# A change to a kernel

A Trainium2 kernel in Tile. Each change is traced through the code before it is run; then its result is given, and at the end why.

## The inputs

From the reference program:

~~~python
D_MODEL = 1024
BATCH = 1
SEQ = 512
DEPTH = 1
CHUNK = 64
Q_BLOCK = 128
N_MEM = 256
EPS = 1e-6
GLA_HEADS = 4
GLA_DK = D_MODEL // 16
GLA_DV = D_MODEL // 8
GLA_LOWRANK = 16
GLA_TAU = 16.0
FOX_HEADS = 8
FOX_DH = D_MODEL // 16
MEM_HEADS = 4
MEM_DH = D_MODEL // 8
D_FF = 4 * D_MODEL
N_BRANCH = 3
GLA_K = GLA_HEADS * GLA_DK
GLA_V = GLA_HEADS * GLA_DV
FOX_W = FOX_HEADS * FOX_DH
MEM_W = MEM_HEADS * MEM_DH
PROJ_SIZES = (GLA_K, GLA_K, GLA_V, GLA_V, GLA_LOWRANK, FOX_W, FOX_W, FOX_W, FOX_HEADS, MEM_W, N_BRANCH * D_MODEL)
D_IN = 2 * GLA_K + 2 * GLA_V + GLA_LOWRANK + 3 * FOX_W + FOX_HEADS + MEM_W + N_BRANCH * D_MODEL
kernel_name = "hybrid_gla_fox_memory_gated_block"
_drawn_inputs = setup_inputs
def setup_inputs(seed: int = 0) -> dict:
    key = jax.random.key(seed)
    ks = jax.random.split(key, 20)
    f32 = jnp.float32
    def nrm(k, shape, fan_in):
        return jax.random.normal(k, shape, f32) * (fan_in ** -0.5)
    def gain(k, shape):
        return 1.0 + 0.02 * jax.random.normal(k, shape, f32)
    L = DEPTH
    return {
        "x": jax.random.normal(ks[0], (BATCH, SEQ, D_MODEL), f32),
        "mem": jax.random.normal(ks[1], (BATCH, N_MEM, D_MODEL), f32),
        "g_mix": gain(ks[2], (L, D_MODEL)),
        "w_in": nrm(ks[3], (L, D_MODEL, D_IN), D_MODEL),
        "w_alpha_up": nrm(ks[4], (L, GLA_LOWRANK, GLA_K), GLA_LOWRANK),
        "b_alpha": 0.02 * jax.random.normal(ks[5], (L, GLA_K), f32),
        "b_forget": jax.random.uniform(ks[6], (L, FOX_HEADS), f32, 1.0, 5.0),
        "g_gla_head": gain(ks[7], (L, GLA_HEADS, GLA_DV)),
        "g_mem": gain(ks[8], (L, D_MODEL)),
        "w_mem_kv": nrm(ks[9], (L, D_MODEL, 2 * MEM_W), D_MODEL),
        "w_gla_o": nrm(ks[10], (L, GLA_V, D_MODEL), GLA_V),
        "w_fox_o": nrm(ks[11], (L, FOX_W, D_MODEL), FOX_W),
        "w_mem_o": nrm(ks[12], (L, MEM_W, D_MODEL), MEM_W),
        "w_out": nrm(ks[13], (L, D_MODEL, D_MODEL), D_MODEL),
        "g_ffn": gain(ks[14], (L, D_MODEL)),
        "w_ff1": nrm(ks[15], (L, D_MODEL, D_FF), D_MODEL),
        "w_ff2": nrm(ks[16], (L, D_FF, D_MODEL), D_FF),
        "g_final": gain(ks[17], (D_MODEL,)),
    }
def setup_inputs(seed=0):
    import zlib
    import numpy as np
    out = dict(_drawn_inputs(seed))
    spreads = {}
    factors = {'g_mix': 3.76,
     'b_alpha': 8.0,
     'g_gla_head': 23.076,
     'g_mem': 8.0,
     'g_ffn': 11.998,
     'g_final': 8.231}
    for name, (base, spread) in spreads.items():
        noise = np.random.default_rng([zlib.crc32(name.encode()), seed]).standard_normal(out[name].shape)
        drawn = base * np.exp(spread * noise) if base else spread * noise
        out[name] = __import__('jax').numpy.asarray(drawn.astype(out[name].dtype))
    for name, factor in factors.items():
        out[name] = (out[name] * factor).astype(out[name].dtype)
    return out
~~~

## The kernel

This version passes the check below. Parts that the changes do not touch are left out, as marked.

~~~python
from contextlib import ExitStack, contextmanager
from functools import partial
from itertools import chain, islice
import concourse.bass as bass
import concourse.tile as tile
from concourse import mybir
from concourse._compat import with_exitstack
F32 = mybir.dt.float32
F32R = mybir.dt.float32r
U8 = mybir.dt.uint8
BF16 = mybir.dt.bfloat16
AF = mybir.ActivationFunctionType
ALU = mybir.AluOpType
AX = mybir.AxisListType
P = 128
D = 1024
S = 512
M = 256
KT = D // P
NT = S // P
# ... lines 21 to 49 left out
def hybrid_block(ctx, tc, chunks, wst, memT, xT, xN, gffn, gfin, wup, cst, out):
    nc = tc.nc
    PSUM = bass.MemoryType.PSUM
    index = {c: i for i, c in enumerate(chunks)}
    uid = [0]
    def nm(s):
        uid[0] += 1
        return f"{s}_{uid[0]}"
    cp = ctx.enter_context(tc.tile_pool(name="const", bufs=1))
    wp = ctx.enter_context(tc.tile_pool(name="weights", bufs=3))
    pmm = ctx.enter_context(tc.tile_pool(name="pmm", bufs=4, space=PSUM))
    pa = ctx.enter_context(tc.tile_pool(name="pa", bufs=4, space=PSUM))
    dram = ctx.enter_context(tc.tile_pool(name="dram", bufs=1, space=bass.MemoryType.DRAM))
    def pool(name, side=None, bufs=1):
        return tc.tile_pool(name=name, bufs=bufs, side=side, reuse_waits="tile")
    def mmt(shape=None):
        return pmm.tile(shape or [P, 512], F32, tag="mm", name=nm("mm"))
    def at_(shape=None):
        return pa.tile(shape or [P, 512], F32, tag="a", name=nm("a"))
    def f(ap):
        return ap.bitcast(F32)
    cst_s = cp.tile([P, 6 * P], F32, name="cst_s")
    ones = cp.tile([P, P], F32, name="ones")
    mhalf = cp.tile([P, 8], F32, name="mhalf")
    cols_s = cp.tile([P, 24], F32, name="cols_s")
    msk_s = cp.tile([P, 2, P], U8, name="msk_s")
    wup_s = cp.tile([P, 264], F32R, name="wup_s")
    ident, tri, mids = (cst_s[:, i * P:(i + 1) * P] for i in range(3))
    cmask = cst_s[:, 5 * P:]
    gmix, ghead = cols_s[:, 0:8], cols_s[:, 16:20]
    def small(pool_, n, tag, name=None, bufs=1):
        return pool_.tile([P, LINE], F32, tag=tag, name=name or nm(tag), bufs=bufs)[:, :n]
    tsum = {(n, q): dram.tile([2 if 0 < q < 4 else 1, P, 1024], F32, name=f"T{n}_{q}") for q in range(5) for n in (1, 2, 3, 4)}
    def sum_ops():
        for n, src, add in ((1, "11", 0), (3, "12", 0), (1, "12", 1), (3, "22", 1), (2, 1, 0), (2, "22", 1), (4, 2, 0), (4, "21", 1)):
            for q in (0, 4, 1, 2, 3):
                i = index["F", q % 4, 0 if q else 1, src] if isinstance(src, str) else None
                yield tsum[n, q], tsum[src, q] if i is None else wst[i:i + (2 if 0 < q < 4 else 1)], add
    sums = [islice(sum_ops(), *x) for x in ((35,), (35, None))]
    late_on, merged, chunk_n, cast_now, low_now, hold = [], [None], [0], [None], [None], [None]
    def next_sum(after):
# ... lines 91 to 97 stand in the diff
                else:
                    d = nc.gpsimd.dma_start(to, src)
            tc.add_manual_dep(d.ins, after.name, mybir.DependencyInfo(mybir.DependencyClass.Sync, mybir.DependencyReason.DATA),
                              reason="pace")
    @contextmanager
    def in_order(*others):
        engines = (mybir.EngineType.DVE, mybir.EngineType.Activation, mybir.EngineType.SP, *others)
        traced = nc.cur_bb.bb.instructions
        last, behind = traced[-1], {}
        yield
        for i in traced[next(k for k in reversed(range(len(traced))) if traced[k] is last) + 1:]:
            if i.engine in engines:
                if i.engine in behind:
                    tc.add_manual_dep(i, behind[i.engine].name, mybir.DependencyInfo(
                        mybir.DependencyClass.NoSync, mybir.DependencyReason.DATA), reason="order")
                behind[i.engine] = i
    def load_w(key, eng=None):
        i = index[key]
        raw = wp.tile([P, 1024], F32, tag="raw", name=nm("raw"))
        (eng or nc.sync).dma_start(raw, wst[i])
        return raw
    def split_w(raw):
        hi = wp.tile([P, 1024], F32R, tag="hi", name=nm("whi"))
        lo = wp.tile([P, 1024], F32R, tag="lo", name=nm("wlo"))
        with tc.issue_after(hold[0]) if hold[0] is not None else ExitStack():
            cast = nc.scalar.copy(hi, raw)
        low_now[0] = nc.vector.tensor_tensor(lo, raw, f(hi), op=ALU.subtract).ins
        cast_now[0] = cast.ins
        next_sum(cast.ins)
        return hi, lo
    def get_w(key):
        return split_w(load_w(key))
    def mm3(ps, lh, ll, rh, rl, start, stop, on=False):
        nc.tensor.matmul(ps, lh, rh, start=start, stop=False, skip_group_check=on)
        nc.tensor.matmul(ps, lh, rl, start=False, stop=False, skip_group_check=on)
        nc.tensor.matmul(ps, ll, rh, start=False, stop=stop, skip_group_check=on)
    def gT(key, rhi, rlo, evac, n=S):
        hi, lo = (t.rearrange("p (k c) -> p k c", k=KT) for t in (get_w(key) if isinstance(key[0], str) else key))
        ps = mmt()
        for k in range(KT):
            mm3(ps[:, :n], hi[:, k, :], lo[:, k, :], rhi[:, k, :], rlo[:, k, :], k == 0, k == KT - 1)
            if k == KT - 1:
                evac(ps)
            yield
    def gN(keys, lhs, nt, mk, evac, tail=1, get=None):
# ... lines 143 to 145 left out
        for js in steps:
            ws = {j: [t.rearrange("p (k c) -> p k c", k=2) for t in (get or get_w)(keys[j])] for j in js}
            for t in range(nt):
                for j in js:
                    for kk in range(2):
                        k = 2 * j + kk
                        a, b = lhs(k, slice(t * P, (t + 1) * P))
                        mm3(pss[t], a, b, ws[j][0][:, kk, :], ws[j][1][:, kk, :], k == 0, k == 2 * n - 1)
                        if k == 2 * n - 1:
                            evac(t, pss[t])
# ... lines 156 to 160 left out
    def weave(steps, units, *gens, shares=None):
# ... lines 162 to 164 left out
        for i, st in enumerate(steps):
            st()
            due = units * sum(shares[:i + 1]) // sum(shares)
            while done < due and next(fill, fill) is not fill:
# ... lines 169 to 172 left out
    def split(hi, lo, src):
        nc.scalar.copy(hi, src)
        return nc.vector.tensor_tensor(lo, src, f(hi), op=ALU.subtract).ins
# ... lines 176 to 192 left out
    uhl = up.tile([P, 2, KT, S], F32R, tag="uhl", name="uhl")
# ... lines 194 to 198 left out
    gkT = [gp.tile([P, S], F32, name=f"gkT{j}") for j in range(2)]
    gqT = [gp.tile([P, S], F32, name=f"gqT{j}") for j in range(2)]
    gv = gp.tile([P, NT, 512], F32, name="gv")
    sg = [gp.tile([P, S], F32, name=f"sg{j}") for j in range(4)]
    ofh = [ofp.tile([P, S], F32R, name=f"ofh{j}") for j in range(4)]
    ofl = [ofp.tile([P, S], F32R, name=f"ofl{j}") for j in range(4)]
# ... lines 205 to 208 left out
    with pool("front") as fp:
# ... lines 210 to 213 left out
        xt = fp.tile([P, KT, S], F32, name="xt")
        pre = {}
        def lead(key, loads=1, parts=1, after=(None, None, None)):
# ... lines 217 to 219 left out
            for i in range(loads):
                sl = slice(i * 1024 // loads, (i + 1) * 1024 // loads)
                with behind(after[0]):
                    d = nc.sync.dma_start(raw[:, sl], wst[index[key]][:, sl]).ins
            for i in range(parts):
                sl = slice(i * 1024 // parts, (i + 1) * 1024 // parts)
                with behind(after[1]):
                    a = nc.scalar.copy(hi[:, sl], raw[:, sl]).ins
                with behind(after[2]):
                    v = nc.vector.tensor_tensor(lo[:, sl], raw[:, sl], f(hi[:, sl]), op=ALU.subtract).ins
                after = yield d, a, v
        def behind(ins):
            return tc.issue_after(ins) if ins is not None else ExitStack()
# ... lines 233 to 241 left out
        def mem_load(eng, j, end=0, after=None):
            n = 2 * M
            at = j and j * P * n + P * 24
            with behind(after):
                return eng.dma_start(mem_s[:, (3 - j) * n:(4 - j) * n + end],
                                     memT[at:at + P * (n + end)].rearrange("(p c) -> p c", p=P)).ins
        mem_load(nc.scalar, 0, 24)
        d = mem_load(nc.scalar, 1)
        with tc.issue_after(d):
            act = nc.scalar.activation(warm, warm, AF.Exp).ins
        vec, load = None, None
        for j in range(4):
            parts = None
            if j > 1:
                load = mem_load(nc.sync, j, after=load)
            for k in (2 * j, 2 * j + 1):
                with behind(act):
                    act = nc.scalar.mul(mxh[:, k, :], memr[:, KT - 1 - k, :], gmem[:, k:k + 1]).ins
                with behind(vec):
                    vec = nc.vector.scalar_tensor_tensor(mxl[:, k, :], memr[:, KT - 1 - k, :], gmem[:, k:k + 1], f(mxh[:, k, :]),
                                                         op0=ALU.mult, op1=ALU.subtract).ins
                if parts is None:
                    parts = lead(chunks[j], 1 if j else 2, 2, (load, act, vec))
                    load, act, vec = next(parts)
                else:
                    _, act, vec = parts.send((None, act, vec))
# ... lines 268 to 272 left out
        next(lead(chunks[4], after=(load, act, vec)))
# ... lines 274 to 276 left out
        def x_square(j):
            sq = fp.tile([P, 2, S], F32, tag="xsq", name=nm("xsq"), bufs=3)
# ... lines 279 to 282 left out
            sqs.append(sq)
# ... lines 284 to 351 left out
        run(islice(mv, 8))
        low = lead_w(chunks[7], vraws[1])
# ... lines 354 to 357 left out
        power = nc.gpsimd.tensor_tensor(rx, ms, mhalf[:, :NT], op=ALU.pow).ins
        tc.add_manual_dep(low().ins, power.name, mybir.DependencyInfo(mybir.DependencyClass.Sync, mybir.DependencyReason.DATA),
                          reason="rest")
        k_copies(range(4))
        run(islice(mv, 2))
# ... lines 363 to 389 left out
        run(islice(mv, 4))
# ... lines 391 to 419 left out
    with pool("fox") as xp:
        gaT = xp.tile([P, S], F32R, tag="oT", name="gaT")
        def ga_evac(ps):
            hold[0] = nc.scalar.activation(gaT, ps, AF.Identity, bias=cols_s[:, 20:21]).ins
            nc.vector.tensor_tensor(gaT[64:96], ps[64:96], f(gaT[64:96]), op=ALU.subtract)
        def proj(c, evac):
            return gT(("T", "w_in", c), uhi, ulo, evac)
# ... lines 427 to 436 left out
        def decay_logs():
# ... lines 438 to 444 left out
            e = nc.scalar.activation(ab, ab, AF.Exp, scale=-1.0).ins
            with tc.issue_after(e):
                for t in range(NT):
                    e = nc.scalar.activation(sg[t][:, :256], sg[t][:, :256], AF.Exp, scale=-1.0).ins
            with tc.issue_after(e):
                e = nc.scalar.activation(ab, ab, AF.Ln, bias=1.0).ins
# ... lines 451 to 481 left out
        def fox_pair(j):
            QK[j] = [xp.tile([P, S], F32R, tag=g, name=nm(g), bufs=2) for g in ("Qh", "Ql", "Kh", "Kl")]
            qh, ql, kh, kl = QK[j]
            def q_evac(ps):
                nc.scalar.mul(qh, ps, 0.125)
                pend.append(lambda: nc.vector.scalar_tensor_tensor(ql, ps, 0.125, f(qh), op0=ALU.mult, op1=ALU.subtract))
            def k_evac(ps):
                nc.scalar.copy(kh, ps)
                pend.append(lambda: nc.vector.tensor_tensor(kl, ps, f(kh), op=ALU.subtract))
# ... lines 491 to 493 left out
        def first_pair():
            evacs = fox_pair(0)
            ws = [[x.rearrange("p (k c) -> p k c", k=KT) for x in pre[chunks[n]]] for n in (8, 9)]
            pss = [mmt() for _ in range(2)]
            for k in range(KT):
                for u in (uhi, ulo):
                    if k == 0:
                        run(islice(mv, 1))
                    for w, ps in zip(ws, pss):
# ... lines 503 to 509 left out
            for w, ps, evac in zip(ws, pss, evacs):
                for k in range(KT):
                    nc.tensor.matmul(ps, w[1][:, k, :], uhi[:, k, :], start=False, stop=k == KT - 1)
                evac(ps)
        pend = []
        def low_parts(after=None):
            with tc.issue_after(after) if after is not None else ExitStack():
                for op in pend:
                    op()
            pend.clear()
        live, rows = {}, {}
# ... lines 521 to 579 left out
        def fox_values(h):
# ... lines 581 to 589 left out
            th = xp.tile([P, S], F32, tag="th", name=nm("th"))
            nc.scalar.copy(th[a], po[b])
            if e == 0:
                live["o"] = xp.tile([P, S], F32, tag="oT", name=nm("oT"))
            oT = live["o"]
            nc.vector.tensor_tensor(oT[a], po[a], th[a], op=ALU.add)
# ... lines 596 to 603 left out
        def v_chunks(c, evac):
            return gN([("N", "w_in", 2 * j, c) for j in range(4)], of(uhi, ulo), NT, mmt, evac)
# ... lines 606 to 609 left out
        run(islice(fv, 16))
        decay_sums()
        run(islice(fv, 4))
# ... lines 613 to 615 left out
        run(islice(fv, 5))
# ... lines 617 to 633 left out
        steps.append((V_, 7, 0))
# ... lines 635 to 639 left out
    mp = mst.enter_context(pool("merge", side="right"))
    acc = [mp.tile([P, D], F32, name=f"acc{t}") for t in range(NT)]
    ogp = mst.enter_context(pool("ogla", side="right"))
    xsp = mst.enter_context(pool("sums", side="right"))
    omst = ExitStack()
    omp = omst.enter_context(pool("omem", side="right"))
    omt = [omp.tile([P, 2, S], F32R, tag=f"om{j}", name=f"om{j}") for j in range(4)]
# ... lines 647 to 649 left out
    def outputs(wo, oh, ol, to):
        for c in range(2):
            ws = [[x.rearrange("p (k c) -> p k c", k=2) for x in get_w(("N", wo, 2 * j, 512 * c))] for j in range(2)]
            for t in range(NT):
                ps = mmt()
                sl = slice(t * P, t * P + P)
                for k in range(4):
                    mm3(ps, oh[k][:, sl], ol[k][:, sl], ws[k // 2][0][:, k % 2, :], ws[k // 2][1][:, k % 2, :], k == 0, k == 3)
                    if k == 3:
                        nc.scalar.copy(half_of(to[t], c), ps)
                    yield
    def gla_g(j, pool_, tag):
        def evac(ps):
            tt = pool_.tile([P, S], F32, tag=tag, name=nm("tt"))
            nc.scalar.activation(tt, ps, AF.Tanh, scale=0.5)
            nc.vector.scalar_tensor_tensor(sg[j], tt, 1.0, ps, op0=ALU.add, op1=ALU.mult)
            nc.vector.tensor_scalar(sg[j], sg[j], ghead[:, j:j + 1], 0.5, op0=ALU.mult, op1=ALU.mult)
        return proj(OFF["gg"] + P * j, evac)
# ... lines 668 to 678 left out
    with pool("mematt") as ap:
        sc = float(P) ** -0.5
        st = {}
        def mem_q(h):
            def evac(ps):
                st["q", h] = [ap.tile([P, S], F32R, tag=g, name=nm(g), bufs=2) for g in ("qh", "ql")]
                split(*st["q", h], ps)
            return proj(OFF["mq"] + P * h, evac)
# ... lines 687 to 709 left out
        def mem_turn(h):
            Pm = st["p", h]
            ph, pl = st["t", h] = [ap.tile([P, 2, S], F32R, tag=g, name=nm(g), bufs=1) for g in ("ph", "pl")]
# ... lines 713 to 728 left out
        weave([partial(fn, i) for fn, i, _ in steps], 48, gla_g(0, mp, "th"), gla_g(1, mp, "th"),
# ... lines 730 to 734 left out
    ogt = [ogp.tile([P, 2, S], F32R, tag=f"og{j}", name=f"og{j}") for j in range(4)]
# ... lines 736 to 740 left out
    with pool("gla") as lp:
# ... lines 742 to 744 left out
        def decays(j):
# ... lines 746 to 759 left out
            kn = lp.tile([P, S], F32, tag="kn", name=nm("kn"))
            kp = lp.tile([P, S], F32, tag="kp", name=nm("kp"))
            kn_ins = nc.vector.tensor_tensor(kn, gkT[j], en, op=ALU.mult).ins
            with tc.issue_after(kn_ins):
                qp, qn = (lp.tile([P, S], F32, tag=g, name=nm(g), bufs=2) for g in ("qpos", "qneg"))
# ... lines 765 to 827 left out
        def gla_turn(h):
# ... lines 829 to 832 left out
            og = lp.tile([P, S], F32, tag="og", name=nm("og"))
# ... lines 834 to 836 left out
        def gate_ready(n):
            ready.append(get_w(gate_key("gate_fox", 1, n)))
        def u_left(n, x):
            to = [omp.tile([P, 1024], F32R, tag=f"om{j}", name=nm("s")) for j in ((0, 1) if n == 1 else (2, 3))]
            lefts[n] = [t.rearrange("p (k t) -> p k t", k=4) for t in to]
# ... lines 842 to 848 left out
            (decays, (0,), 13), (key_turn, (0,), 5), (gla_scores, (0,), 2), (decays, (1,), 9), (key_turn, (1,), 4),
            (gla_values, (0,), 3), (gla_scores, (1,), 5), (gla_turn, (0,), 0), (gla_turn, (1,), 4), (gla_values, (1,), 10),
            (u_lefts, (), 0), (gate_ready, (0,), 0), (gla_turn, (2,), 6), (gate_ready, (1,), 0), (gla_turn, (3,), 0))
        weave([partial(fn, *a) for fn, a, _ in steps], 64, gla_k(1), gla_q(1),
              outputs("w_mem_o", omh, oml, ymem), gla_g(2, lp, "og"), gla_g(3, lp, "og"), shares=[n for *_, n in steps])
    gst.close()
    hp = ctx.enter_context(pool("h"))
    def h_tile(t, name):
        return hp.tile([P, D], F32, tag=f"h{t}", name=nm(name))
    hss = small(hp, 2 * NT, "hss").rearrange("p (t c) -> p t c", c=2)
    def sumsq(sq, src, t, c, n):
        nc.scalar.activation(sq, src[:, 512 * c:512 * c + 512], AF.Square, accum_out=hss[:, t, n:n + 1])
        if n == 0:
            nc.vector.tensor_scalar(hss[:, t, 0:1], hss[:, t, 0:1], 1.0 / D, EPS, op0=ALU.mult, op1=ALU.add)
    def rms_tile(pool_, t):
        ms = pool_.tile([P, 1], F32, tag="ms", name=nm("ms"), bufs=2)
        r = pool_.tile([P, 1], F32, tag="rr", name=nm("rr"), bufs=2)
        nc.vector.tensor_scalar(ms, hss[:, t, 1:2], 1.0 / D, hss[:, t, 0:1], op0=ALU.mult, op1=ALU.add)
        nc.gpsimd.tensor_tensor(r, ms, mhalf[:, :1], op=ALU.pow)
        return r
    late = ExitStack()
    with pool("outp") as op_:
        def own_tile(i, g):
            return op_.tile([P, 1024], F32R, tag=f"f{i}{g}", name=nm(f"f{i}{g}"))
        quad = lambda t: t.rearrange("p (k t) -> p k t", k=4)
        S1, S4 = (lefts[n] for n in (1, 4))
        S2 = [quad(own_tile(1, g)) for g in "hl"]
        S3 = [t[:, 0:4, 256:512] for t in (uhi, ulo)]
        GATE = {1: [t[:, 0:4, 0:256] for t in (uhi, ulo)], 2: [t[:, 4:8, 0:256] for t in (uhi, ulo)],
                4: [t[:, 4:8, 256:512] for t in (uhi, ulo)], 5: S1, 6: S2, 3: S4, 7: S3}
        def left(to, raw):
            nc.scalar.copy(to[0], raw)
            nc.vector.tensor_tensor(to[1], raw, f(to[0]), op=ALU.subtract)
        def vec(to, x, y, op=ALU.add):
            return nc.vector.tensor_tensor(to, x, y, op=op).ins
        GATES = ("gate_fox", "gate_mem", "gate_gla")
        ORDER = (1, 2, 5, 3, 6, 7, 4)
        rounds = [(g, n) for g in range(3) for n in ORDER]
        rounds[-1:] = [("Y", 1), (2, 4), ("Y", 0), ("O", 1), ("O", 0)]
# ... lines 888 to 894 stand in the diff
            g, n = r
            raws[r, c] = load_w({"Y": ("N", "w_gla_o", 2 * c, 512 * n), "O": ("N", "w_out", 4 * n + 2 * c, 0)}[g] if g in ("Y", "O")
                                else gate_key(GATES[g], n, c))
        def load_sum(g, n, other):
            nc.sync.dma_start(sum_tile(g, n, other), wst[index[gate_key(GATES[g], "12" if other else "11", n)]])
        def plus(g, n, other, b):
            nc.gpsimd.dma_start(sum_tile(g, n, other), wst[index[gate_key(GATES[g], b, n)]], accum_op=ALU.add)
        def source(r, c):
            return raws[r, c] if (r, c) in raws else sum_tile(r[0], c, r[1] == 7)
        def pair_tiles():
            split_n[0] += 1
            if split_n[0] % 4:
                return [wp.tile([P, 1024], F32R, tag=x, name=nm(x)) for x in ("hi", "lo")]
            return [own_tile(0, x) for x in "hl"]
        def high(r, c):
            ws[r, c] = pair_tiles()
            next_sum(nc.scalar.copy(ws[r, c][0], source(r, c)).ins)
        def low(r, c):
            hi, lo = ws[r, c]
            nc.vector.tensor_tensor(lo, source(r, c), f(hi), op=ALU.subtract)
            if r[0] not in ("Y", "O") and r[1] in (1, 5, 6) and r != (0, 1):
                plus(r[0], c, 0, {1: "12", 5: "22", 6: "21"}[r[1]])
        def mms(r, t):
            g, n = r
            if g in ("Y", "O"):
                lh, ll = (ogh, ogl) if g == "Y" else ([x[:, 4 * n + k] for k in range(4)] for x in (mh, ml))
                if t == 0 and r != ("O", 0):
                    wide[g, n] = [(at_ if g == "O" or n else mmt)() for _ in range(NT)]
                ps = wide[g, n or int(g == "O")][t]
                start, stop = r != ("O", 0), r != ("O", 1)
            else:
                lh, ll = ([x[:, k] for k in range(4)] for x in GATE[n])
                if t == 0 and n in (1, 2, 5):
                    cur[n] = [(at_ if n == 2 else mmt)() for _ in range(2)]
                ps = cur[{1: 1, 6: 1, 7: 1, 4: 1, 2: 2, 5: 5, 3: 5}[n]][t]
                start, stop = n in (1, 2, 5), True
            for c in range(2):
                wh, wl = (x.rearrange("p (k c) -> p k c", k=2) for x in ws[r, c])
                for k in range(2):
                    kk = 2 * c + k
                    mm3(ps, lh[kk][:, spans[t]], ll[kk][:, spans[t]], wh[:, k, :], wl[:, k, :], start and kk == 0, stop and kk == 3,
                        g not in ("Y", "O"))
        def buffer(m):
            return op_.tile([P, 2, S], F32, tag=f"ct{m}" if m < 2 else "f3h", name=nm("ct"))
# ... lines 939 to 947 stand in the diff
                last_merge(n, t)
            if g == "O" and n == 0:
                res_evac(0)(t, wide["O", 1][t])
            if n == 1 and g in (0, 1, 2):
                if t == 0:
                    th[g, 0, 0] = buffer(0)
                nc.scalar.copy(th[g, 0, 0][:, t], cur[1][t])
            if n == 2:
                vec(th[g, 0, 0][:, t], th[g, 0, 0][:, t], cur[2][t])
                tanh(g, 0, 0, t)
            if n == 5:
                if t == 0:
                    th[g, 1, 1] = buffer(1)
                nc.scalar.copy(th[g, 1, 1][:, t], cur[5][t])
            if n == 6:
                if t == 0:
                    th[g, 0, 1] = buffer(2)
                x = th[g, 0, 1][:, t]
                nc.scalar.copy(x, cur[1][t])
                vec(x, cur[5][t], x, ALU.subtract)
                tanh(g, 0, 1, t)
            if n == 7:
                x = th[g, 1, 1][:, t]
                vec(x, x, cur[1][t], ALU.subtract)
                tanh(g, 1, 1, t)
            if n == 4:
                if t == 0:
                    th[g, 1, 0] = buffer(2)
                nc.scalar.activation(th[g, 1, 0][:, t], cur[1][t], AF.Tanh, scale=0.5)
                if g < 2:
                    todo.append((g, 1, 0, t))
        def merge(g, i, c, half):
            t = 2 * i + half
            x, a = th[g, i, c][:, half], half_of(acc[t], c)
            if g == 0:
# ... lines 983 to 989 stand in the diff
            vec(a, a, x)
        def turn(t, c):
            pt = (at_ if c else mmt)([P, 4, P])
            for k in range(4):
                nc.tensor.transpose(pt[:, k, :], half_of(acc[t], c)[:, k * P:(k + 1) * P], ident)
            h, l = (x[:, 4 * c:4 * c + 4, spans[t]] for x in (mh, ml))
            nc.scalar.mul(h, pt, 0.5)
            nc.vector.scalar_tensor_tensor(l, pt, 0.5, f(h), op0=ALU.mult, op1=ALU.subtract)
        def sum_three():
            x = xsum[2]
            nc.vector.scalar_tensor_tensor(x, x, -1.0, A22[0], op0=ALU.mult, op1=ALU.subtract)
            vec(x, x, A22[1], ALU.subtract)
        def res_evac(c):
            def go(t, ps):
                cs = slice(512 * c, 512 * c + 512)
                added[t] = nc.vector.tensor_tensor(hN[t][:, cs], hN[t][:, cs], ps, op=ALU.add).ins
                sumsq(unp[0].tile([P, 512], F32, tag="hsq", name=nm("hsq"), bufs=2), hN[t], t, c, c)
                if c == 1:
                    r = rms_tile(unp[0], t)
                    un[t] = unp[0].tile([P, D], F32, tag="un", name=nm("un"), bufs=2)
                    for g in range(2):
                        gs_ = slice(512 * g, 512 * g + 512)
                        scaled[t] = nc.vector.scalar_tensor_tensor(un[t][:, gs_], hN[t][:, gs_], r, gf[:, gs_],
                                                                   op0=ALU.mult, op1=ALU.mult).ins
            return go
        unp, un, added, scaled = [], {}, {}, {}
        at_round = {r: i for i, r in enumerate(rounds)}
        loads, early, after = {}, {}, {}
        def at(when, key, fn, *args, shift=0):
            when.setdefault(max(0, at_round[key] + shift), []).append((fn, args))
        for g in range(3):
            for c in range(2):
                at(loads, (g, 1), get, (g, 2), c, shift=-3)
            for c in range(2):
                at(loads, (g, 1), get, (g, 3), c, shift=c)
                at(loads, (g, 5), plus, g, c, 1, "22")
                if g < 2:
                    at(loads, (g, 7), load_sum, g + 1, c, 0)
                    at(loads, (g, 4), load_sum, g + 1, c, 1)
        for r, back in ((("Y", 1), -4), (("Y", 0), -2), (("O", 1), -2), (("O", 0), -2)):
            for c in range(2):
                at(loads, r, get, r, c, shift=back)
        for r, fn, *args in (((0, 5), left, S2, xsum[2]), ((0, 5), sum_three),
                             ((0, 6), left, S3, xsum[2])):
            at(early if r[1] == 6 else after, r, fn, *args)
        def go(when, i):
            for fn, args in when.get(i, []):
                fn(*args)
        ws.update({((0, 1), n): w for n, w in enumerate(ready)})
        split_n[0] = 2
        mh = ml = None
        hN, now = [], [rounds[0]]
        with in_order(mybir.EngineType.Pool):
            for other in range(2):
                for n in range(2):
                    load_sum(0, n, other)
            for n in range(2):
                plus(0, n, 0, "12")
            for i, r in enumerate(rounds):
                now[0] = r
                if r == (2, 7):
                    omst.close()
                    mhp = late.enter_context(pool("mhl"))
                    mh, ml = (mhp.tile([P, KT, S], F32R, name=x) for x in ("mh", "ml"))
                if r == ("Y", 0):
                    hN += [h_tile(t, "h") for t in range(NT)]
                    gf = hp.tile([P, D], F32, tag="gf", name="gf")
                    for t in (2, 3, 0, 1):
                        nc.sync.dma_start(hN[t], xN[t * P:(t + 1) * P, :])
                    nc.sync.dma_start(gf, gffn)
                if r == ("O", 0):
                    mst.close()
                    unp.append(late.enter_context(pool("un")))
# ... lines 1063 to 1088 stand in the diff
        b11, b12 = ([bp.tile([P, 1024], F32, name=f"b{n}{i}") for i in range(2)] for n in ("11", "12"))
        plain = {(0, 0): b11[0], (0, 1): b11[1], (1, 0): b12[0], (1, 1): b12[1]}
        own_n = [0]
        def own_w(key):
            hi, lo = (own_tile(own_n[0] % 4, g) for g in "hl")
            own_n[0] += 1
            split(hi, lo, load_w(key))
            return hi, lo
        def out_w(key):
            return own_w(key) if key[2] < 4 else get_w(key)
        c1 = gN([("N", "w_out", 2 * j, 512) for j in range(4)], of(mh, ml), NT, mmt, res_evac(1), tail=4, get=out_w)
        run(islice(c1, 24))
        with tc.issue_after(cast_now[0]), tc.issue_after(low_now[0]):
            ws = [own_w(("F", 0, 0, b)) for b in ("11", "21")]
        def u2_turn(t):
            for g in range(2):
                pt = at_([P, 4, P])
                for k in range(4):
                    nc.tensor.transpose(pt[:, k, :], un[t][:, (4 * g + k) * P:(4 * g + k + 1) * P], ident)
                sl = slice(t % 2 * P, t % 2 * P + P)
                if g or t < 2:
                    last = split(*(x[:, 2 * g + t // 2, :, sl] for x in u2), pt)
                copy = nc.scalar.copy(plain[t // 2, g].rearrange("p (k t) -> p k t", k=4)[:, :, sl], pt).ins
            return last, copy
        U2 = {1: (u2, 0), 2: (u2, 2), 3: (u2, 1), 4: (u2, 3)}
        def first_mms(n, w, ps, go=None, low_last=False):
            wh, wl = (t.rearrange("p (a k c) -> p a k c", a=2, k=4) for t in w)
            (uh, ul), s = U2[n]
            def mm(a, k, x, y, start, stop):
                nc.tensor.matmul(ps[:, a, :], x[:, a, k, :], y[:, s, k, :], start=start, stop=stop, skip_group_check=go is not None)
            for low in range(1 + low_last):
                for a in range(2):
                    for k in range(4):
                        if not low:
                            mm(a, k, wh, uh, k == 0 if go is None else go and a == k == 0, False)
                            mm(a, k, wh, ul, False, False)
                        if low or not low_last:
                            mm(a, k, wl, uh, False, k == 3 and (go is None or a == 1))
                        yield
        banks = [[mmt([P, 2, 256]) for _ in range(2)] for _ in range(2)]
        u2_turn(0)
        run(islice(c1, 5))
# ... lines 1131 to 1133 left out
        run(first_mms(1, ws[0], banks[0][0], True))
        rest = first_mms(2, ws[1], banks[0][1], True)
        run(islice(rest, 4))
# ... lines 1137 to 1140 left out
    with pool("ff") as yp:
# ... lines 1142 to 1148 left out
        held = {}
        def scratch():
            return yp.tile([P, S], F32, tag="sq", name=nm("sq"), bufs=2)
        def sub(to, x, y, op=ALU.subtract):
            return nc.vector.tensor_tensor(to, x, y, op=op).ins
        def add(to, x, op=ALU.add):
            return nc.vector.tensor_tensor(to, to, x, op=op).ins
        split_now = [None, None]
        def split_b(raw):
            hi, lo = (wp.tile([P, 1024], F32R, tag=g, name=nm(g)) for g in ("hi", "lo"))
            split_now[0] = nc.scalar.copy(hi, raw).ins
            split_now[1] = nc.vector.tensor_tensor(lo, raw, f(hi), op=ALU.subtract).ins
            return hi, lo
        load_n = [0]
        def fetch(src):
            load_n[0] += 1
            raw = (yp if load_n[0] % 4 == 0 else wp).tile([P, 1024], F32, tag="raw", name=nm("raw"))
            nc.sync.dma_start(raw, src)
            return raw
        def ring(src):
            return split_b(fetch(src))
# ... lines 1170 to 1172 left out
        def left(i, slot, src):
            split(ch[i][:, slot, :], cl[i][:, slot, :], src)
# ... lines 1175 to 1187 left out
        def first_quarter():
# ... lines 1189 to 1192 left out
            raws, ws = {}, {}
            def get(n, i):
                raws[n, i] = fetch(block(0, n, i))
            def high(n, i):
                hi, lo = (wp.tile([P, 1024], F32R, tag=g, name=nm(g)) for g in ("hi", "lo"))
                ws[n, i] = hi, lo
                nc.scalar.copy(hi, raws[n, i])
            def low(n, i):
                hi, lo = ws[n, i]
                return nc.vector.tensor_tensor(lo, raws[n, i], f(hi), op=ALU.subtract).ins
            def mms(n, i):
                run(first_mms(n, ws[n, i], banks[i][n in (2, 5, 3)], n in (1, 2, 5), True))
            def part(x, src, lows=False):
                x = [z.rearrange("p k t -> p (k t)") for z in x]
                if not lows:
                    nc.scalar.copy(x[0], src)
                else:
                    nc.vector.tensor_tensor(x[1], src, f(x[0]), op=ALU.subtract)
            sums = [[x[:, n] for x in u2s] for n in range(3)]
            fours = [[x[:, 1, 2 * k:2 * k + 2, :] for x in u2] for k in range(2)]
            def left_high(i, slot, src):
                nc.scalar.copy(ch[i][:, slot, :], src)
            def left_low(i, slot, src):
                nc.vector.tensor_tensor(cl[i][:, slot, :], src, f(ch[i][:, slot, :]), op=ALU.subtract)
            for n, behind in ((1, added[3]), (2, scaled[3])):
                get(n, 1)
                high(n, 1)
# ... lines 1220 to 1225 left out
            with tc.issue_after(norm_end[0]), tc.issue_after(norm_end[1]), in_order():
                nc.scalar.copy(o11[0], flat[0][1])
                sub(b_22, b_21, b_22)
                high(5, 0)
                add(o11[0], flat[0][0])
                part(sums[0], b_22)
                low(5, 0)
                get(6, 0)
                part(sums[0], b_22, True)
# ... lines 1235 to 1238 left out
                high(5, 1)
                nc.scalar.copy(o11[1], flat[1][1])
                left_high(0, 0, o11[0])
                part(sums[1], b_11)
# ... lines 1243 to 1245 left out
                part(sums[1], b_11, True)
                high(6, 0)
# ... lines 1248 to 1251 left out
                high(6, 1)
# ... lines 1253 to 1262 left out
                high(3, 0)
# ... lines 1264 to 1272 left out
                part(sums[2], b_21)
                part(sums[2], b_21, True)
                high(3, 1)
# ... lines 1276 to 1278 left out
                high(7, 0)
# ... lines 1280 to 1290 left out
                high(7, 1)
# ... lines 1292 to 1296 left out
                high(4, 0)
# ... lines 1298 to 1302 left out
                high(4, 1)
# ... lines 1304 to 1310 left out
                def second(n, i, ps):
                    w = [x.rearrange("p (k c) -> p k c", k=2) for x in ws[n, 2 + i]]
# ... lines 1313 to 1318 left out
                for i in range(2):
                    raws[1, 2 + i] = raws[5, 2 + i] = b11[i]
                high(1, 2)
                low(1, 2)
                square(0)
                high(1, 3)
# ... lines 1325 to 1330 left out
                high(2, 2)
# ... lines 1332 to 1336 left out
                high(2, 3)
# ... lines 1338 to 1345 left out
                high(5, 2)
# ... lines 1347 to 1350 left out
                high(5, 3)
# ... lines 1352 to 1359 left out
            def rest():
                for t in range(2):
                    evac(0, 2, t, two[t])
# ... lines 1363 to 1390 left out
        def joint_product(n, w, to):
            wh, wl = (t.rearrange("p (a k c) -> p a k c", a=2, k=4) for t in w)
            u = u2j[:, :, 0] if n == 1 else u2sj[:, :, 0]
            for a in range(2):
# ... lines 1395 to 1398 left out
                x = to[:, 256 * a:256 * a + 256]
# ... lines 1400 to 1412 left out
        def evac(q, n, t, ps):
            if n in (1, 2):
                add(C(0, 0, t), ps)
            if n == 3:
                add(C(0, 1, t), ps)
            if n == 6:
                add(C(0, 1, t), ps, ALU.subtract)
                if q == 0:
                    nc.scalar.copy(R7[t], ps)
                else:
                    add(R7[t], ps)
            if n == 7:
                add(R7[t], ps)
            if n == 4:
                add(C(1, 0, t), ps)
        CHAIN = (3, 6, 7, 4)
        LEFT = {1: 0, 2: 1, 5: 2, 3: 0, 6: 3, 7: 1, 4: 2}
        def load_blocks(q):
            for b, to in (("11", b11), ("12", b12)):
                for i in range(2):
                    last = nc.sync.dma_start(to[i], wst[index["B", q, i, b]]).ins
            return last
        def factor_raw(q, n, i):
            if n in (2, 3):
                return fetch(wst[index["B", q, i, {2: "21", 3: "22"}[n]]])
            to, x = {1: (b11, None), 5: (b11, "12"), 6: (b11, "22"), 7: (b12, "22"), 4: (b11, "21")}[n]
            if x is not None:
                nc.gpsimd.dma_start(to[i], wst[index["B", q, i, x]], accum_op=ALU.add)
            return to[i]
        def second_mms(q, n, js, ps, w, ts=range(2), cols=slice(0, 512), fresh=None):
            keep, on = n in (1, 5), q == NQ - 1 and n in CHAIN
            first, end = fresh or (not (keep and q or on), not keep or q == NQ - 1)
            for t in ts:
# ... lines 1446 to 1450 left out
                if q < NQ - 1 and js[-1] == 1 and not keep and (q or n != 2):
                    evac(q, n, t, ps[t])
# ... lines 1453 to 1470 left out
        def last_product():
            q = NQ - 1
            ws, raws, two = {}, {}, [mmt() for _ in range(2)]
            one, five = held[1], held[5]
            def get(n, i):
                raws[n, i] = factor_raw(q, n, i)
            def high(n, i):
                ws[n, i] = [wp.tile([P, 1024], F32R, tag=g, name=nm(g)) for g in ("hi", "lo")]
                nc.scalar.copy(ws[n, i][0], raws[n, i])
            def low(n, i):
                hi, lo = ws[n, i]
                nc.vector.tensor_tensor(lo, raws[n, i], f(hi), op=ALU.subtract)
            def mms(n, *js, to=None, **kw):
                w = {i: [x.rearrange("p (k c) -> p k c", k=2) for x in ws[n, i]] for i in js}
                second_mms(q, n, js, to or {2: two, 5: five, 3: five}.get(n, one), w, **kw)
            def left_high(i, slot, src):
                nc.scalar.copy(ch[i][:, slot, :], src)
            def left_low(i, slot, src):
                nc.vector.tensor_tensor(cl[i][:, slot, :], src, f(ch[i][:, slot, :]), op=ALU.subtract)
# ... lines 1490 to 1516 left out
            with in_order():
                for i in range(2):
                    high(1, i)
# ... lines 1520 to 1523 left out
                high(2, 0)
# ... lines 1525 to 1530 left out
                high(2, 1)
# ... lines 1532 to 1537 left out
                high(5, 0)
# ... lines 1539 to 1542 left out
                high(5, 1)
# ... lines 1544 to 1551 left out
                high(3, 0)
# ... lines 1553 to 1556 left out
                high(3, 1)
# ... lines 1558 to 1564 left out
                high(6, 0)
# ... lines 1566 to 1570 left out
                high(6, 1)
# ... lines 1572 to 1577 left out
                high(7, 0)
# ... lines 1579 to 1584 left out
                high(7, 1)
# ... lines 1586 to 1591 left out
                high(4, 0)
# ... lines 1593 to 1601 left out
                high(4, 1)
# ... lines 1603 to 1619 left out
                mms(4, 0, 1, ts=[1], to=[None, one[1][:, :256]], cols=slice(0, 256))
# ... lines 1621 to 1626 left out
                mms(4, 0, 1, ts=[1], to=[None, rest], cols=slice(256, 512), fresh=(True, True))
# ... lines 1628 to 1701 left out
    same = (s // 64) == (t // 64)
# ... lines 1703 to 1717 left out
def build(chunks, arrays):
# ... lines 1719 to 1722 left out
    out = nc.dram_tensor("out_0_dram", (S, D), F32, kind="ExternalOutput").ap()
# ... lines 1724 to 1727 left out
def kernel(**inputs):
# ... lines 1729 to 1732 left out
    return r.results[0]["out_0_dram"].reshape(1, S, D)
~~~

## The check

Each version is built for the chip and then run in the instruction-level simulator with its race detector on. The run must end, and the outputs must be finite and agree with the reference within bounds. A version can fail by a data race, a semaphore race, a deadlock, NaN or inf, wrong values, a read of memory that it has not written, or a refusal by the build. The simulator fills memory that was never written with NaN and refuses most reads of bytes that still belong to an earlier tile. Tile gives a tile its slot at its first write; tiles of one tag take their slots in the order in which the code first writes them, while other ready work may be reordered; a deadlock over slots is found when the kernel is built.

## Change 1, to the kernel above

~~~diff
--- before.py
+++ after.py
@@ -91,7 +91,7 @@
         chunk_n[0] += 1
         if chunk_n[0] <= 7:
             return
-        for to, src, add_ in islice(sums[len(late_on)], 1 if late_on or chunk_n[0] <= 14 else 2):
+        for to, src, add_ in islice(sums[len(late_on)], 2 if chunk_n[0] <= 16 else 1):
             with tc.issue_after(merged[0]) if late_on else ExitStack():
                 if add_:
                     d = nc.gpsimd.dma_start(to, src, accum_op=ALU.add, max_dma_last_dim=8192)
@@ -888,7 +888,7 @@
         pair = [[h_tile(2 * m + n, "wb") for n in range(2)] for m in range(2)]
         def sum_tile(g, n, other):
             return pair[(g + other) % 2][n]
-        raws, ws, cur, th, wide, todo = {}, {}, {}, {}, {}, []
+        raws, ws, cur, th, wide, todo, bent = {}, {}, {}, {}, {}, [], []
         spans = [slice(t * P, t * P + P) for t in range(NT)]
         split_n = [0]
         def get(r, c):
@@ -939,9 +939,13 @@
         def tanh(g, i, c, t):
             x = th[g, i, c]
             if t:
+                bent.append((x, (g, i, c)))
+        def bend():
+            for x, to in bent:
                 nc.scalar.activation(x, x, AF.Tanh, scale=0.5)
-                if g < 2:
-                    todo.extend((g, i, c, t) for t in range(2))
+                if to[0] < 2:
+                    todo.extend((*to, t) for t in range(2))
+            bent.clear()
         def evac(r, t):
             g, n = r
             if g == "Y":
@@ -983,7 +987,7 @@
                 nc.vector.scalar_tensor_tensor(a, x, 1.0, a, op0=ALU.add, op1=ALU.mult)
             else:
                 nc.vector.scalar_tensor_tensor(x, x, 1.0, half_of(ymem[t], c), op0=ALU.add, op1=ALU.mult)
-                merged[0] = nc.gpsimd.tensor_tensor(a, a, x, op=ALU.add).ins
+                merged[0] = vec(a, a, x)
         def last_merge(c, t):
             x, a = th[2, t // 2, c][:, t % 2], half_of(acc[t], c)
             nc.vector.scalar_tensor_tensor(x, x, 1.0, wide["Y", c][t], op0=ALU.add, op1=ALU.mult)
@@ -1063,26 +1067,29 @@
                 go(loads, i)
                 go(early, i)
                 n = NT if r[0] in ("Y", "O") else 2
-                parts, due = todo[:2], [(r2, c) for r2 in rounds[i + 1:i + 2] for c in range(2)]
-                del todo[:2]
+                parts, due = todo[:1], [(r2, c) for r2 in rounds[i + 1:i + 2] for c in range(2)]
+                del todo[:1]
                 for t in range(n):
                     mms(r, t)
-                    if t:
+                    if t == 0:
+                        for x in parts:
+                            merge(*x)
+                        if i:
+                            evac(rounds[i - 1], NT - 1 if rounds[i - 1][0] in ("Y", "O") else 1)
+                        for x in due:
+                            high(*x)
+                            low(*x)
+                        bend()
+                        go(after, i)
+                        if r == (2, 7):
+                            late_on.append(1)
+                    else:
                         evac(r, t - 1)
                     if r == ("Y", 0):
                         turn(t, 1)
                     if r == ("O", 1):
                         turn(t, 0)
-                    if t == 0:
-                        for x in parts:
-                            merge(*x)
-                        for x in due:
-                            high(*x)
-                            low(*x)
-                        go(after, i)
-                        if r == (2, 7):
-                            late_on.append(1)
-                evac(r, n - 1)
+            evac(r, n - 1)
         u2j = up.tile([P, 2, 4, 4, 256], F32R, tag="uhl", name="u2")
         u2 = [u2j[:, i] for i in range(2)]
         bp = ctx.enter_context(pool("blocks", side="right"))
~~~

### Trace

1. The diff in order.
- `next_sum`: the count of DRAM sums per call becomes 2 up to `chunk_n` 16, then 1. It touches `tsum` and the Pool DMA queue.
- `bent` is a new list. `tanh` only records the tile, and `bend` issues the activation and extends `todo`.
- `merge`: the last add for g = 1 moves from Pool to DVE (SBUF `acc`, `th`), and `merged[0]` is now a DVE instruction.
- Round loop: `todo[:1]` instead of `todo[:2]`. The last evacuation of each round moves into the next round after `mms(r, 0)`. `bend()` and the `high`/`low` pairs follow it. The final `evac` stands after the loop.
- Tags touched: `mm` (4 banks), `a` (4 banks), `ct0`, `ct1`, `f3h`.

2. `next_sum`. Does any sum get lost? The first slice has 35 items. Calls 8 to 16 give 18, and later calls give 1 each, so 17 more calls are enough. The weight casts before `late_on` (`fv`, the outputs, the gates and three g's of rounds) exceed that. The second slice gives 5 items at one per call, as before. `accum_op` chains on `tsum` are tracked by Tile, so only their timing shifts. This place closes on the count.

3. `merged[0] = vec(a, a, x)`. The operands are F32 in SBUF, legal for DVE. `tc.issue_after(merged[0])` now adds edges only to DVE instructions in that block. The block traces a Pool DMA, which therefore gets no edge from it. The DMA still has its Sync edge on the cast, `after.name`. Its data is `tsum` and `wst`, unrelated to `acc`. No hazard arises.

4. Round numbers. ORDER is 1,2,5,3,6,7,4, so g=0 takes i=0..6, g=1 takes i=7..13, and g=2 takes i=14..19 for n = 1,2,5,3,6,7. Then come ("Y",1) at 20, (2,4) at 21, ("Y",0) at 22, ("O",1) at 23 and ("O",0) at 24.

5. Within one g, does a later matmul overwrite a PSUM half before its delayed read? At i=3, `mms((0,3),0)` adds into `cur[5][0]`, whose copy was traced at i=2, t=1. Next `evac((0,5),1)` reads `cur[5][1]`, and `mms(r,1)` comes after it. At i=5, `mms((0,7),0)` changes `cur[1][0]` only, then `evac((0,6),1)` reads `cur[1][1]`. At i=6, `evac((0,7),1)` reads `cur[1][1]` before `mms((0,4),1)`. Halves are separate tiles, so these reads see the right sums.

6. Across g, which tile does `evac((0,4),1)` read? At i=7, `mms((1,1),0)` runs first: `if t == 0 and n in (1, 2, 5): cur[n] = [...]`. That rebinds `cur[1]` to two new tiles. Only tile 0 is written. Then `evac(rounds[i - 1], 1)` executes `nc.scalar.activation(th[g, 1, 0][:, t], cur[1][t], AF.Tanh, scale=0.5)` with t=1. `cur[1][1]` is now the fresh tile, first written by `mms((1,1),1)` later in program order. The old product half is never read. This is a read of an unwritten tile, and it recurs at i=14. It is a fault on every schedule; how the builder treats a read that precedes the first write is not printed.

7. `bend` contents. At i=2, after `evac((0,2),1)`, it applies Tanh to both halves of `th[0,0,0]` and adds two entries. Similarly, n=6 bends at i=5 and n=7 at i=6. For g=2, `th[2,1,1]` bends at i=20, t=0, before `evac(("Y",1),0)` calls `last_merge`. The order is sound for those.

8. Does one merge per round free the `th` buffers in time? `parts` is taken before `bend`. Running the queue for g=0:
- i=3: 000 half 0; i=4: 000 half 1; i=5: none.
- i=6: 001 half 0. Then `bend` adds 011 twice, and `evac((0,4),0)` appends 010 half 0.
- i=7: 001 half 1; i=8, 9: 011; i=10, 11: 010.

`th[0,1,0] = buffer(2)` is first written at i=6, t=1. `buffer(2)` has tag `f3h`, and `pool("outp")` has `bufs=1`, so that ACT write needs `th[0,0,1]` released. Its last reader is the DVE merge at i=7, first among the DVE work there. That merge needs a tanh from i=5 and no ACT instruction after the write. The scheduler can take DVE first. No cycle at this point.

9. The same for g=1. After i=9 the queue is 010 half 0, 010 half 1, 100 half 0, 100 half 1.
- i=10, 11: 010. i=12: 100 half 0; then `bend` adds 101 twice. i=13: 100 half 1; then 111 twice and 110 half 0 are appended.
- i=14: 101 half 0. i=15: 101 half 1.

`ct0` and `ct1` are fine: `th[1,0,0]` is written at i=7 after merges at 3 and 4. `th[1,1,1]` is written at i=9, t=1, after the 011 merges at 8 and 9. `th[2,0,0]` is written at i=14 after merges at 12 and 13.

`f3h` is different. `th[1,1,0] = buffer(2)` is first written by an ACT activation at i=13, t=1, call it X. The slot belongs to `th[1,0,1]`, whose last reader is the DVE merge of 101 half 1 at i=15, two rounds later.

10. Does anything tie that merge to ACT work behind X? At i=14 the block runs `high(*x)` then `low(*x)` for round 15. `high` is `nc.scalar.copy`, on ACT. `low` is `nc.vector.tensor_tensor(lo, source, f(hi))`, on DVE, and needs `hi`. The loop stands under `with in_order(mybir.EngineType.Pool)`, which chains every Activation and every DVE instruction in traced order. Therefore:
- X waits for the merge of 101 half 1 to release `f3h`.
- That merge, on DVE at i=15, stands behind `low` of i=14.
- `low` waits for `high` of i=14.
- `high` stands behind X on ACT.

The cycle closes. Reordering is excluded by the NoSync edges, and one slot offers no alternative. With `todo[:2]` both halves of 101 would leave together.

11. Other places. `wide` tiles are keyed by (g, n), so the delayed Y and O evacuations find their own tiles. `("O",0)` half 3 is handled by the final `evac`. PSUM `mm` use stays at two `cur[1]` and two `cur[5]` tiles. No further fault appears there.

12. Weighing. Two faults are certain: the stale binding of `cur[1][1]` at i=7, and the slot cycle over `f3h` at i=13 to 15. The first would show as an unwritten read in the simulator, unless the build objects to it. The second is met while the build assigns slots, before any simulation. The forecast is a deadlock at build, with the unwritten read as the main alternative.

Verdict before the run: it deadlocks (chance of passing: 3 in 100).

### Result

The version deadlocked.

~~~text
DeadlockException: Deadlock detected!
Tile raw_571_3607 (needed by I-3608, InstDMACopy from kernel.py::117) is waiting for a slot of tag 'raw' of pool 'weights' (bufs=3); all of that tag's slots are held by raw_547_3444, raw_548_3446, raw_563_3566.
Tile ct_562_3564 (needed by I-3565, InstActivation from kernel.py::980) is waiting for a slot of tag 'f3h' of pool 'outp' (bufs=1); all of that tag's slots are held by ct_553_3481.
If the tiles on a line above must be live at the same time, raise bufs= for their tag or give some of them another tag.
  line 1738, in kernel: nc = build(chunks, arrays)
  line 1731, in build: with tile.TileContext(nc, schedule_with_timeline_sim=True) as tc:
~~~

## Trying a fix

Steps 9 and 10 found it: `ct_562_3564` is `th[1,1,0]`, awaited by the n = 4 activation; `ct_553_3481` is `th[1,0,1]`, held in `f3h` by `todo[:1]`. `raw_571_3607` queues behind the same stall. Step 6's stale `cur[1]` is mended too.

~~~diff
--- before.py
+++ after.py
@@ -928,4 +928,6 @@
                     cur[n] = [(at_ if n == 2 else mmt)() for _ in range(2)]
                 ps = cur[{1: 1, 6: 1, 7: 1, 4: 1, 2: 2, 5: 5, 3: 5}[n]][t]
+                if n == 4:
+                    cur[4] = cur[1]
                 start, stop = n in (1, 2, 5), True
             for c in range(2):
@@ -978,5 +980,5 @@
                 if t == 0:
                     th[g, 1, 0] = buffer(2)
-                nc.scalar.activation(th[g, 1, 0][:, t], cur[1][t], AF.Tanh, scale=0.5)
+                nc.scalar.activation(th[g, 1, 0][:, t], cur[4][t], AF.Tanh, scale=0.5)
                 if g < 2:
                     todo.append((g, 1, 0, t))
@@ -1068,6 +1070,6 @@
                 go(early, i)
                 n = NT if r[0] in ("Y", "O") else 2
-                parts, due = todo[:1], [(r2, c) for r2 in rounds[i + 1:i + 2] for c in range(2)]
-                del todo[:1]
+                parts, due = todo[:2], [(r2, c) for r2 in rounds[i + 1:i + 2] for c in range(2)]
+                del todo[:2]
                 for t in range(n):
                     mms(r, t)
~~~

With two merges per round both halves of `th[1,0,1]` leave at i=13, t=0, before the activation that takes `f3h`; for g = 0 the same happens at i=6. `cur[4]` keeps the finished pair of banks across the rebinding at i=7 and i=14. The held bank needs no fifth `mm` slot, because the `cur[5]` pair is free by then. What remains is risk in left-out lines and in the changed pace of the DRAM sums. Chance of passing: 85 in 100.

The patched version passed the check.

The run confirms the patched version as a whole under the check; it was not run on a chip. The patch cures the slot cycle for the check and, by the code, the stale binding too, though neither hunk was run alone. It gives up the spreading of merges to one per round and keeps the delayed evacuation, `bend` and the DVE add. A separate tag for `th[g, 1, 0]` was another place to mend; the lines that would show whether SBUF has room for one more buffer are not printed.

## Why change 1 failed

The rule comes from the code: `pool("outp")` has `bufs=1`, and `in_order(mybir.EngineType.Pool)` keeps DVE and Activation in traced order. A tile's last reader must therefore not stand behind work that waits for the slot's next writer. Before the change `todo[:2]` and prompt evacuation protected these lines: both halves of 101 merged at i=12, before the write at i=13.

The second fault, mended with the first, has its own rule: a delayed read must keep the tile that its round wrote, not look it up in `cur` after a rebinding.

On a chip. The build stops while the instructions are being ordered, so no program exists and nothing reaches a chip.

The trace in hindsight. Steps 9 and 10 decided it and hold on a recount.

Step 11's "PSUM `mm` use stays at two `cur[1]` and two `cur[5]` tiles" is false: `wide["Y", 0]` takes four `mmt()` tiles at i=22.

Its "No further fault appears there" stops short of `f3h` for g=2. With one merge per round the halves of 110 leave at i=18 and i=19, while `th[2,0,1]` is first written at i=18, t=1. The DVE `vec(x, cur[5][t], x, ALU.subtract)` of that evacuation needs the new tile and stands ahead of the merge at i=19, so a second cycle follows. With `todo[:2]` the halves of 110 leave at i=15.

Step 9's verdict on `ct1` holds, though it leaves out `th[2,1,1]`. That tile is written at i=16, before the 111 half 1 merge of i=17, but no DVE work that needs it lies between.

Step 6's stale `cur[1][1]` follows from the code. No run showed it alone, because the build stopped first, and the patched version removes it with `cur[4]`. The result settles step 12's doubt about which fault is met first.

To carry over. When a change drains a work queue more slowly or delays its filling under forced engine order, recount for each single-slot tag the round of the last reader and of the next first write, through the last round. Where the write comes first, follow the instructions between them on both engines. Where a read is delayed past a rebinding, check which tile the name then gives.
